# Shifted start columns for the hidden and normalised-activation tiles, and the stick-breaking attention pair rewritten to handle both heads together

A Trainium2 kernel in Tile, reviewed for correctness before it was run.

## The reference

~~~python
import jax, jax.numpy as jnp
from jax import lax
import numpy as np
D_MODEL = 2048
BATCH = 1
SEQ = 256
DEPTH = 2
CHUNK = 64
N_EVEN = (DEPTH + 1) // 2
N_ODD = DEPTH // 2
SB_HEAD_DIM = 64
SB_WIDTH = D_MODEL // 2
SB_HEADS = SB_WIDTH // SB_HEAD_DIM
SB_BLOCK = 128
RW_HEAD_DIM = 64
RW_WIDTH = D_MODEL // 2
RW_HEADS = RW_WIDTH // RW_HEAD_DIM
DECAY_LORA = 64
ICL_LORA = 64
GATE_LORA = 160
LNX_EPS = 64e-5
RW_SHIFT_WIDTH = 3 * RW_WIDTH + DECAY_LORA + ICL_LORA + GATE_LORA
EVEN_IN_WIDTH = 3 * SB_WIDTH + RW_SHIFT_WIDTH
EVEN_OUT_WIDTH = SB_WIDTH + RW_WIDTH
SGU_WIDTH = D_MODEL
SGU_GROUPS = 8
SGU_BLOCK = 128
LN_EPS = 1e-5
FFN_HIDDEN = 4 * D_MODEL
RMS_EPS = 1e-6
kernel_name = "hybrid_stickbreak_rwkv7_sgu_stream_encoder"
F32 = jnp.float32
def rms_norm(x, g):
    x32 = x.astype(F32)
    y = x32 * lax.rsqrt(jnp.mean(x32 * x32, axis=-1, keepdims=True) + RMS_EPS)
    return (y * g.astype(F32)).astype(x.dtype)
def token_shift(z, mu):
    prev = jnp.pad(z[:, :-1], ((0, 0), (1, 0), (0, 0)))
    return z + (prev - z) * mu
def stick_breaking_attention(q, k, v):
    T, Dh = q.shape[2], q.shape[3]
    scale = Dh ** -0.5
    outs = []
    for blk in range(T // SB_BLOCK):
        q0 = blk * SB_BLOCK
        kv_len = q0 + SB_BLOCK
        qb = q[:, :, q0:kv_len].astype(F32)
        kb = k[:, :, :kv_len].astype(F32)
        vb = v[:, :, :kv_len].astype(F32)
        z = jnp.einsum('bhtd,bhsd->bhts', qb, kb) * scale
        t_pos = q0 + jnp.arange(SB_BLOCK)
        s_pos = jnp.arange(kv_len)
        visible = s_pos[None, :] < t_pos[:, None]
        log_keep = jnp.where(visible, jax.nn.log_sigmoid(-z), 0.0)
        tail = lax.cumsum(log_keep, axis=3, reverse=True)
        tail_excl = jnp.concatenate([tail[..., 1:], jnp.zeros_like(tail[..., :1])], axis=-1)
        w = jnp.where(visible, jnp.exp(jax.nn.log_sigmoid(z) + tail_excl), 0.0)
        outs.append(jnp.einsum('bhts,bhsd->bhtd', w, vb))
    return jnp.concatenate(outs, axis=2).astype(q.dtype)
def rwkv7_time_mix(zb, mu, w_up, w0, a_up, a0, g_up, k_k, k_a, r_k, lnx_w, lnx_b):
    B, T, _ = zb.shape
    zs = token_shift(zb, mu)
    idx = [RW_WIDTH, 2 * RW_WIDTH, 3 * RW_WIDTH, 3 * RW_WIDTH + DECAY_LORA,
           3 * RW_WIDTH + DECAY_LORA + ICL_LORA]
    r, k, v, xw, xa, xg = jnp.split(zs, idx, axis=-1)
    w_log = -jax.nn.softplus(-(w0 + jnp.tanh(xw) @ w_up).astype(F32)) - 0.5
    decay = jnp.exp(-jnp.exp(w_log))
    a = jax.nn.sigmoid((a0 + xa @ a_up).astype(F32))
    g = jax.nn.sigmoid(xg) @ g_up
    def heads(t):
        return t.reshape(B, T, RW_HEADS, RW_HEAD_DIM)
    r32 = r.astype(F32)
    k32 = k.astype(F32)
    v32 = heads(v.astype(F32))
    kk = heads(k32 * k_k.astype(F32))
    kk = kk / jnp.maximum(jnp.sqrt(jnp.sum(kk * kk, axis=-1, keepdims=True)), 1e-12)
    k_mod = heads(k32 * (1.0 + (a - 1.0) * k_a.astype(F32)))
    r_h = heads(r32)
    a_h = heads(a)
    w_h = heads(decay)
    def step(S, inp):
        r_t, w_t, k_t, v_t, kk_t, a_t = inp
        sa = jnp.einsum('bhvk,bhk->bhv', S, -kk_t)
        S = (S * w_t[:, :, None, :] + sa[..., None] * (kk_t * a_t)[:, :, None, :]
             + v_t[..., None] * k_t[:, :, None, :])
        y = jnp.einsum('bhvk,bhk->bhv', S, r_t)
        return S, y
    xs = tuple(jnp.moveaxis(t, 1, 0) for t in (r_h, w_h, k_mod, v32, kk, a_h))
    S0 = jnp.zeros((B, RW_HEADS, RW_HEAD_DIM, RW_HEAD_DIM), F32)
    _, y = lax.scan(step, S0, xs)
    y = jnp.moveaxis(y, 0, 1)
    mean = jnp.mean(y, axis=-1, keepdims=True)
    var = jnp.mean(jnp.square(y - mean), axis=-1, keepdims=True)
    y = ((y - mean) * lax.rsqrt(var + LNX_EPS)).reshape(B, T, RW_WIDTH)
    y = y * lnx_w.astype(F32) + lnx_b.astype(F32)
    bonus = jnp.sum(r_h * k_mod * r_k.astype(F32), axis=-1, keepdims=True) * v32
    y = (y + bonus.reshape(B, T, RW_WIDTH)) * g.astype(F32)
    return y.astype(zb.dtype)
def even_mixer(h, w_in, mu, w_up, w0, a_up, a0, g_up, k_k, k_a, r_k, lnx_w, lnx_b, w_out):
    B, T, _ = h.shape
    z = h @ w_in
    z_sb, z_rw = z[..., :3 * SB_WIDTH], z[..., 3 * SB_WIDTH:]
    q, k, v = jnp.split(z_sb, 3, axis=-1)
    def sb_heads(t):
        return t.reshape(B, T, SB_HEADS, SB_HEAD_DIM).transpose(0, 2, 1, 3)
    o_sb = stick_breaking_attention(sb_heads(q), sb_heads(k), sb_heads(v))
    o_sb = o_sb.transpose(0, 2, 1, 3).reshape(B, T, SB_WIDTH)
    o_rw = rwkv7_time_mix(z_rw, mu, w_up, w0, a_up, a0, g_up, k_k, k_a, r_k, lnx_w, lnx_b)
    return jnp.concatenate([o_sb.astype(h.dtype), o_rw.astype(h.dtype)], axis=-1) @ w_out
def odd_mixer(h, w_in, ln_g, ln_b, w_s, b_s, w_out):
    B, T, _ = h.shape
    zc = jax.nn.gelu(h @ w_in, approximate=False)
    u, v = jnp.split(zc, 2, axis=-1)
    v32 = v.astype(F32)
    mean = jnp.mean(v32, axis=-1, keepdims=True)
    var = jnp.mean(jnp.square(v32 - mean), axis=-1, keepdims=True)
    v32 = (v32 - mean) * lax.rsqrt(var + LN_EPS) * ln_g.astype(F32) + ln_b.astype(F32)
    nb = T // SGU_BLOCK
    v32 = v32.reshape(B, nb, SGU_BLOCK, SGU_GROUPS, SGU_WIDTH // SGU_GROUPS)
    chunk_id = jnp.arange(SGU_BLOCK) // CHUNK
    mask = chunk_id[None, :] <= chunk_id[:, None]
    ws = jnp.where(mask[None], w_s.astype(F32), 0.0)
    mixed = jnp.einsum('gts,bnsgc->bntgc', ws, v32) + b_s.astype(F32).T[None, None, :, :, None]
    y = u * mixed.reshape(B, T, SGU_WIDTH).astype(u.dtype)
    return y @ w_out
def squared_relu_mlp(h, w1, w2):
    return jnp.square(jax.nn.relu(h @ w1)) @ w2
def setup_inputs(seed: int = 0) -> dict:
    key = jax.random.key(seed)
    ks = jax.random.split(key, 32)
    n = jax.random.normal
    D = D_MODEL
    inp = {}
    inp["x"] = n(ks[0], (BATCH, SEQ, D), F32)
    inp["norm_mix"] = 1.0 + 0.02 * n(ks[1], (DEPTH, D), F32)
    inp["norm_ffn"] = 1.0 + 0.02 * n(ks[2], (DEPTH, D), F32)
    inp["norm_final"] = 1.0 + 0.02 * n(ks[3], (D,), F32)
    inp["even_w_in"] = n(ks[4], (N_EVEN, D, EVEN_IN_WIDTH), F32) * D ** -0.5
    inp["even_mu"] = jax.random.uniform(ks[5], (N_EVEN, RW_SHIFT_WIDTH), F32)
    inp["even_w_up"] = n(ks[6], (N_EVEN, DECAY_LORA, RW_WIDTH), F32) * 0.5 * DECAY_LORA ** -0.5
    inp["even_w0"] = 0.5 * n(ks[7], (N_EVEN, RW_WIDTH), F32)
    inp["even_a_up"] = n(ks[8], (N_EVEN, ICL_LORA, RW_WIDTH), F32) * ICL_LORA ** -0.5
    inp["even_a0"] = 0.1 * n(ks[9], (N_EVEN, RW_WIDTH), F32)
    inp["even_g_up"] = n(ks[10], (N_EVEN, GATE_LORA, RW_WIDTH), F32) * GATE_LORA ** -0.5
    inp["even_k_k"] = 0.85 + 0.02 * n(ks[11], (N_EVEN, RW_WIDTH), F32)
    inp["even_k_a"] = 1.0 + 0.02 * n(ks[12], (N_EVEN, RW_WIDTH), F32)
    inp["even_r_k"] = 0.1 * n(ks[13], (N_EVEN, RW_HEADS, RW_HEAD_DIM), F32)
    inp["even_lnx_w"] = 1.0 + 0.02 * n(ks[14], (N_EVEN, RW_WIDTH), F32)
    inp["even_lnx_b"] = 0.02 * n(ks[15], (N_EVEN, RW_WIDTH), F32)
    inp["even_w_out"] = n(ks[16], (N_EVEN, EVEN_OUT_WIDTH, D), F32) * EVEN_OUT_WIDTH ** -0.5
    inp["odd_w_in"] = n(ks[17], (N_ODD, D, 2 * SGU_WIDTH), F32) * D ** -0.5
    inp["odd_ln_g"] = 1.0 + 0.02 * n(ks[18], (N_ODD, SGU_WIDTH), F32)
    inp["odd_ln_b"] = 0.02 * n(ks[19], (N_ODD, SGU_WIDTH), F32)
    inp["odd_w_s"] = n(ks[20], (N_ODD, SGU_GROUPS, SGU_BLOCK, SGU_BLOCK), F32) * SGU_BLOCK ** -0.5
    inp["odd_b_s"] = 1.0 + 0.1 * n(ks[21], (N_ODD, SGU_GROUPS, SGU_BLOCK), F32)
    inp["odd_w_out"] = n(ks[22], (N_ODD, SGU_WIDTH, D), F32) * SGU_WIDTH ** -0.5
    inp["ffn_w1"] = n(ks[23], (DEPTH, D, FFN_HIDDEN), F32) * D ** -0.5
    inp["ffn_w2"] = n(ks[24], (DEPTH, FFN_HIDDEN, D), F32) * FFN_HIDDEN ** -0.5
    return inp
def reference(x, norm_mix, norm_ffn, norm_final,
              even_w_in, even_mu, even_w_up, even_w0, even_a_up, even_a0, even_g_up,
              even_k_k, even_k_a, even_r_k, even_lnx_w, even_lnx_b, even_w_out,
              odd_w_in, odd_ln_g, odd_ln_b, odd_w_s, odd_b_s, odd_w_out,
              ffn_w1, ffn_w2):
    for layer in range(DEPTH):
        i = layer // 2
        h = rms_norm(x, norm_mix[layer])
        if layer % 2 == 0:
            mix = even_mixer(h, even_w_in[i], even_mu[i], even_w_up[i], even_w0[i],
                             even_a_up[i], even_a0[i], even_g_up[i], even_k_k[i],
                             even_k_a[i], even_r_k[i], even_lnx_w[i], even_lnx_b[i],
                             even_w_out[i])
        else:
            mix = odd_mixer(h, odd_w_in[i], odd_ln_g[i], odd_ln_b[i], odd_w_s[i],
                            odd_b_s[i], odd_w_out[i])
        x = x + mix.astype(x.dtype)
        h = rms_norm(x, norm_ffn[layer])
        x = x + squared_relu_mlp(h, ffn_w1[layer], ffn_w2[layer]).astype(x.dtype)
    return rms_norm(x, norm_final)
_first_inputs = setup_inputs
def setup_inputs(seed=0):
    import zlib
    import numpy as np
    out = dict(_first_inputs(seed))
    spreads = {}
    factors = {'norm_final': 8.629,
     'even_a0': 2.956,
     'even_k_k': 64.0,
     'even_k_a': 5.86,
     'even_lnx_w': 7.496,
     'even_lnx_b': 7.319,
     'odd_ln_g': 28.636,
     'odd_ln_b': 28.449,
     'norm_ffn': 4.388,
     'odd_b_s': 4.65}
    for name, (base, spread) in spreads.items():
        noise = np.random.default_rng([zlib.crc32(name.encode()), seed]).standard_normal(out[name].shape)
        drawn = base * np.exp(spread * noise) if base else spread * noise
        out[name] = __import__('jax').numpy.asarray(drawn.astype(out[name].dtype))
    for name, factor in factors.items():
        out[name] = (out[name] * factor).astype(out[name].dtype)
    return out
_narrow_inputs = setup_inputs
def setup_inputs(seed=0):
    out = dict(_narrow_inputs(seed))
    wider = {'norm_final': 3.32, 'even_k_k': 8.94, 'odd_ln_g': 5.34, 'odd_ln_b': 5.42, 'odd_b_s': 5.53}
    for name, times in wider.items():
        mean = out[name].mean()
        out[name] = (mean + times * (out[name] - mean)).astype(out[name].dtype)
    return out
_drawn_inputs = setup_inputs
def setup_inputs(seed=0):
    import zlib
    import numpy as np
    out = dict(_drawn_inputs(seed))
    spreads = {}
    factors = {}
    for name, (base, spread) in spreads.items():
        noise = np.random.default_rng([zlib.crc32(name.encode()), seed]).standard_normal(out[name].shape)
        drawn = base * np.exp(spread * noise) if base else spread * noise
        out[name] = __import__('jax').numpy.asarray(drawn.astype(out[name].dtype))
    for name, factor in factors.items():
        out[name] = (out[name] * factor).astype(out[name].dtype)
    return out
~~~

## The kernel before

This version passed the check below.

Parts that the change does not touch are left out, as marked.

~~~python
from contextlib import ExitStack
import numpy as np
import concourse.bass as bass
import concourse.tile as tile
from concourse import mybir
F32 = mybir.dt.float32
F32R = mybir.dt.float32r
I32 = mybir.dt.int32
AF = mybir.ActivationFunctionType
ALU = mybir.AluOpType
AX = mybir.AxisListType
P = 128
T = 256
D = 2048
KT = D // P
HID = 4 * D
SBW = 1024
RWW = 1024
RW0 = 3 * SBW
NPAIR = 8
C = 64
NCH = T // C
KG = 2
NKG = KT // KG
NW = 512
RMS_EPS = 1e-6
LN_EPS = 1e-5
LNX_EPS = 64e-5
HALF_DECAY = 0.5 * float(np.exp(-0.5))
CENTRE = float(np.exp(-HALF_DECAY * (C // 2)))
HB = C // 2
LEVELS = (2, 4, 8, 16)
_CONST_PARTS = [
    ("ident", 128), ("bones", 128), ("mask2", 128),
    ("id32", HB), ("pair", C), ("lvl", HB * len(LEVELS)), ("reset", NCH * (C + 1)), ("ramp", C + 1),
]
CONST_OFF = {}
# ... lines 38 to 41 left out
NCONST = _o
def make_consts():
# ... lines 44 to 49 left out
    f = np.arange(C)
    put("ident", np.eye(P))
    put("bones", (p[:, None] // C == p[None, :] // C).astype(np.float32))
    strict = (q[:, None] < f[None, :]).astype(np.float32)
# ... lines 54 to 64 left out
    put("ramp", np.broadcast_to(np.arange(C + 1) - C // 2, (P, C + 1)).astype(np.float32))
    return c
PARAM_ROWS = {}
_PARAM_LIST = [
    ("norm_mix", 32), ("pad", 96), ("norm_ffn", 32), ("even_mu", 27), ("even_w0", 8), ("even_a0", 8),
    ("even_k_k", 8), ("even_k_a", 8), ("even_r_k", 8), ("even_lnx_w", 8), ("even_lnx_b", 8),
]
_o = 0
for _n, _w in _PARAM_LIST:
    if _o < P < _o + _w:
        _o = P
    PARAM_ROWS[_n] = _o
    _o += _w
NPROW = (_o + P - 1) // P
NPROWS = NPROW * P
DEEP = 5
ROT_ALL = "gggmmmll"
ROT_TWO = "gggmmm"
W_PK, W_RS, W_YN = 2, 8, 4
class Net:
    def __init__(self, ctx, tc, aps):
        self.ctx, self.tc, self.nc, self.aps = ctx, tc, tc.nc, aps
        nc = self.nc
        pool = lambda name, bufs, **kw: ctx.enter_context(tc.tile_pool(name=name, bufs=bufs, **kw))
        self.cp = pool("const", 1)
        self.xp = pool("res", 1)
        self.hp = pool("hid", 16)
        self.wp = pool("wts", 3)
        self.tp = pool("tmp", 3)
        self.pg = pool("psg", 3, space=bass.MemoryType.PSUM)
        self.pm = pool("psm", 3, space=bass.MemoryType.PSUM)
        self.pl = pool("psl", 2, space=bass.MemoryType.PSUM)
        self.bg = []
        self.done = set()
        self.tick = 0
# ... lines 100 to 104 left out
    def bank(self, name="m"):
        return self.pm.tile([P, 512], F32, name=name, tag="m")
    def tmp(self, name, cols=T, bufs=2, tag=None):
        kw = {"bufs": bufs, "tag": tag or name}
        return self.tp.tile([P, cols], F32, name=name, **kw)
    def load_consts(self):
        nc, a = self.nc, self.aps
        self.consts = self.cp.tile([P, NCONST], F32, name="consts")
        o1 = CONST_OFF["ident"][1]
        nc.scalar.dma_start(self.consts[:, 0:o1], a["consts"][:, 0:o1])
        self.cv = {n: self.consts[:, o:o + w] for n, (o, w) in CONST_OFF.items()}
        self.ident = self.cv["ident"]
        self.ones = self.cp.tile([P, P], F32, name="ones")
        nc.gpsimd.memset(self.ones, 1.0)
        self.xT = self.xp.tile([P, KT, T], F32, name="xT")
        prow = self.hp.tile([P, 512], F32, name="prow", tag="h")
        nc.gpsimd.memset(prow, 0.0)
        rows = [prow[:, i * P:(i + 1) * P] for i in range(NPROW)]
        def put(name, ap, n, w=P, q=nc.gpsimd):
            r0 = PARAM_ROWS[name]
            t, r = rows[r0 // P], r0 % P
            q.dma_start(t[r:r + n, 0:w], ap)
        put("norm_mix", a["norm_mix"].rearrange("l (k p) -> (l k) p", p=P), 32, q=nc.scalar)
        x = a["x"][0].rearrange("(b p) d -> p b d", p=P)
        self.xst = self.xp.tile([P, 2, 4, 6], F32, name="xst")
        self.xrow = []
        for g in range(4):
            self.xrow.append([])
            for b in range(2):
                t = self.hp.tile([P, 512], F32, name="xrow", tag="h")
                nc.sync.dma_start(t, x[:, b, g * 512:(g + 1) * 512])
                self.xrow[g].append(t)
        put("norm_ffn", a["norm_ffn"].rearrange("l (k p) -> (l k) p", p=P), 32)
        mu = a["even_mu"]
        put("even_mu", mu[0, 0:3328].rearrange("(k p) -> k p", p=P), 26)
        r = PARAM_ROWS["even_mu"] + 26
        nc.gpsimd.dma_start(rows[r // P][r % P:r % P + 1, 0:32], mu[0:1, 3328:3360])
        for n in ("w0", "a0", "k_k", "k_a", "lnx_w", "lnx_b"):
            put("even_" + n, a["even_" + n][0].rearrange("(k p) -> k p", p=P), 8)
        put("even_r_k", a["even_r_k"][0].rearrange("(k h) p -> k (h p)", h=2), 8)
        self.par = self.cp.tile([P, NPROWS], F32, name="par")
        self.prow = rows
    def params_transpose(self, i):
        nc = self.nc
        ps = self.bank("ps_par")
        nc.tensor.transpose(ps[:, 0:P], self.prow[i], self.ident)
        nc.vector.tensor_copy(self.par[:, i * P:(i + 1) * P], ps[:, 0:P])
    def pcol(self, name, k):
        c = PARAM_ROWS[name] + k
        return self.par[:, c:c + 1]
    def load_x(self, g):
        nc = self.nc
        for kk in range(0, 4, 2):
            ps = self.bank("ps_x")
            for j in range(2):
                for b in range(2):
                    nc.tensor.transpose(
                        ps[:, j * T + b * P:j * T + (b + 1) * P],
                        self.xrow[g][b][:, (kk + j) * P:(kk + j + 1) * P], self.ident)
            k = g * 4 + kk
            for j in range(2):
                self.norm_tile(k + j, stats=False, src=ps[:, j * T:(j + 1) * T])
            nc.scalar.copy(self.xT[:, k:k + 2], ps.rearrange("p (a t) -> p a t", a=2))
        for b in range(2):
            nc.vector.bn_stats(self.xst[:, b, g], self.xrow[g][b])
    def first_stats(self):
        nc = self.nc
        for i in range(1, NPROW):
            self.params_transpose(i)
        m = self.xp.tile([P, 2], F32, name="mcol")
        mv = self.xp.tile([P, 2, 2], F32, name="mv0")
        for b in range(2):
            nc.vector.bn_aggr(mv[:, b], self.xst[:, b])
        nc.vector.tensor_tensor(m, mv[:, :, 0], mv[:, :, 0], op=ALU.mult)
        nc.vector.scalar_tensor_tensor(m, m, RMS_EPS, mv[:, :, 1], op0=ALU.add, op1=ALU.add)
        self.rcol = self.xp.tile([P, 2], F32, name="rcol")
        q = self.xp.tile([P, 2], F32, name="rcq")
        self.rsqrt(self.rcol, m, q)
        ps = self.bank("ps_rr")
        for b in range(2):
            dg = self.tmp("comb")
            nc.vector.tensor_scalar(dg[:, 0:P], self.ident, self.rcol[:, b:b + 1], None, op0=ALU.mult)
            nc.tensor.matmul(ps[:, b * P:(b + 1) * P], self.ones, dg[:, 0:P], start=True, stop=True)
        self.rrow = self.xp.tile([P, T], F32, name="rrow")
        nc.vector.tensor_copy(self.rrow, ps[:, 0:T])
    def new_norm(self, name, layer):
        self.xg = self.xp.tile([P, KT, 2 * T], F32R, name="xg")
        self.acc = self.xp.tile([P, T], F32, name="acc")
        self.gname, self.glayer = name, layer
    def norm_tile(self, k, stats=True, src=None):
        nc = self.nc
        g = self.pcol(self.gname, self.glayer * KT + k)
        x = self.xT[:, k] if src is None else src
        hi = self.xg[:, k, 0:T]
        nc.scalar.activation(hi, x, AF.Copy, scale=g)
        nc.vector.scalar_tensor_tensor(self.xg[:, k, T:2 * T], x, g, self.xg.bitcast(F32)[:, k, 0:T],
                                       op0=ALU.mult, op1=ALU.subtract)
        if not stats:
            return
        if k == 0:
            nc.gpsimd.tensor_tensor(self.acc, x, x, op=ALU.mult)
        else:
            sq = self.tmp("sq", bufs=2)
            nc.gpsimd.tensor_tensor(sq, x, x, op=ALU.mult)
            nc.gpsimd.tensor_tensor(self.acc, self.acc, sq, op=ALU.add)
    def mean_sq(self):
        nc = self.nc
        ps = self.bank("ps_ms")
        nc.tensor.matmul(ps[:, 0:T], self.ones, self.acc, start=True, stop=True)
        m = self.tmp("hr", bufs=2)
        nc.vector.tensor_scalar(m, ps[:, 0:T], 1.0 / D, RMS_EPS, op0=ALU.mult, op1=ALU.add)
        return m
    def mean_sq_col(self):
        nc = self.nc
        ps = self.bank("ps_mc")
        for b in range(2):
            nc.tensor.matmul(ps[:, b:b + 1], self.acc[:, b * P:(b + 1) * P], self.ones[:, 0:1], start=True, stop=True)
        m = self.xp.tile([P, 2], F32, name="mcol")
        nc.vector.tensor_scalar(m, ps[:, 0:2], 1.0 / D, RMS_EPS, op0=ALU.mult, op1=ALU.add)
        return m
    def rsqrt(self, out, m, q):
        nc = self.nc
# ... lines 227 to 240 left out
    def rstd_row(self):
        m = self.mean_sq()
        r = self.xp.tile([P, T], F32, name="rrow")
# ... lines 244 to 246 left out
    def rstd_col(self):
        m = self.mean_sq_col()
        r = self.xp.tile([P, 2], F32, name="rcol")
        q = self.xp.tile([P, 2], F32, name="rcq")
        self.rsqrt(r, m, q)
        return r
    def weights(self, w, rows0, kg, segs, ks, dst=None):
# ... lines 254 to 257 left out
        if self.deep is None or self.nraw < 3:
            raw = full(self.wp.tile([P, KG, NW], F32, name="raw", bufs=3))
        else:
            raw = full(self.deep.tile([P, KG, NW], F32, name="rawd", bufs=DEEP))
# ... lines 262 to 273 left out
        if dst is None:
            hi = full(self.wp.tile([P, KG, NW], F32R, name="hi"))
            lo = full(self.wp.tile([P, KG, NW], F32R, name="lo"))
# ... lines 277 to 281 left out
    def banks(self, n):
        out = []
        for _ in range(n):
            kind = self.rot[self.nb % len(self.rot)]
            self.nb += 1
            if kind == "g":
                out.append(self.pg.tile([P, 512], F32, name="g"))
            elif kind == "m":
                out.append(self.bank("gm"))
            else:
                out.append(self.pl.tile([P, 512], F32, name="gl", tag="py"))
# ... lines 293 to 303 left out
    def run(self, gen, steps=None):
        while steps is None or steps > 0:
# ... lines 306 to 308 left out
            if steps:
                steps -= 1
    def gemm_a(self, *args, **kw):
        self.run(self.gemm_a_steps(*args, **kw))
    def gemm_b(self, *args, **kw):
        self.run(self.gemm_b_steps(*args, **kw))
    def gemm_n(self, *args, **kw):
        self.run(self.gemm_n_steps(*args, **kw))
    def gemm_a_steps(self, w, rows0, segs, widths, opnd, evac, kgs=tuple(range(NKG)), pre=None):
# ... lines 318 to 389 left out
    def combine(self, ps, rows=P, out=None):
        nc = self.nc
        t = self.tmp("cross", bufs=2)
        nc.scalar.copy(t[0:rows], ps[0:rows, T:2 * T])
        a = self.tmp("comb") if out is None else out
        nc.vector.tensor_tensor(a[0:rows], ps[0:rows, 0:T], t[0:rows], op=ALU.add)
        return a
    def split(self, h, src):
        nc = self.nc
        nc.scalar.copy(h[:, 0:T], src)
        nc.vector.tensor_tensor(h[:, T:2 * T], src, h.bitcast(F32)[:, 0:T], op=ALU.subtract)
    def add_residual(self, w, kgs, opnd, narrow=False):
        nc = self.nc
        def part(k0, n):
            def evac(i, ps):
                k = k0 + i
                a = ps if narrow else self.combine(ps)
                nc.vector.tensor_tensor(self.xT[:, k], self.xT[:, k], a, op=ALU.add)
                self.norm_tile(k)
            steps = self.gemm_n_steps if narrow else self.gemm_a_steps
            if n == 2:
                return steps(w, 0, [(k0 * P, n * P)], [P] * n, opnd, evac, (2, 3, 0, 1), kg_size=2 * KG)
            return steps(w, 0, [(k0 * P, n * P)], [P] * n, opnd, evac, kgs)
        if narrow:
            first, second = part(0, 4), part(4, 2)
# ... lines 415 to 418 left out
            for k0, n in ((6, 4), (10, 4), (14, 2)):
                self.run(part(k0, n))
        else:
            for k0 in range(0, KT, 4):
                self.run(part(k0, 4))
    def ffn(self, layer, last):
        nc = self.nc
        w1, w2 = self.aps["ffn_w1"][layer], self.aps["ffn_w2"][layer]
        xg = self.xg
        inv = self.xp.tile([P, 2 if last else T], F32, name="invc" if last else "inv")
        def stats():
            nc.vector.reciprocal(inv, self.mean_sq_col() if last else self.mean_sq())
            if last:
                self.to_tokens()
        for q in range(4):
            hs = [self.hp.tile([P, 2 * T], F32R, name="h") for _ in range(KT)]
            for c in range(4):
                def evac(n, ps):
                    a = self.combine(ps)
                    h = self.tmp("hr", bufs=2)
                    nc.vector.scalar_tensor_tensor(h, a, 0.0, a, op0=ALU.max, op1=ALU.mult)
                    self.split(hs[c * 4 + n], h)
                self.gemm_a(w1, 0, [(q * D + c * NW, NW)], [P] * 4, lambda k: xg[:, k], evac,
                            pre=stats if q == 0 and c == 0 else None)
            if last:
                for c in range(4):
                    def evac(b, ps, c0=c * NW, cols=NW):
                        xv = self.xtok[:, b, c0:c0 + cols]
# ... lines 447 to 449 left out
                    if q == 3 and c == 3:
                        self.gemm_last(w2, q * D, c * NW, lambda k: hs[k], evac)
                    else:
                        self.gemm_b(w2, q * D, c * NW, lambda k: hs[k], evac)
                continue
            if q == 3:
                self.new_norm("norm_mix", layer + 1)
            for c in range(4):
                def evac(n, ps):
                    k = c * 4 + n
                    a = self.combine(ps)
                    if q < 3:
                        nc.gpsimd.tensor_tensor(a, a, inv, op=ALU.mult)
                        nc.gpsimd.tensor_tensor(self.xT[:, k], self.xT[:, k], a, op=ALU.add)
                    else:
                        nc.vector.tensor_tensor(a, a, inv, op=ALU.mult)
                        nc.vector.tensor_tensor(self.xT[:, k], self.xT[:, k], a, op=ALU.add)
                        self.norm_tile(k)
                self.gemm_a(w2, q * D, [(c * NW, NW)], [P] * 4, lambda k: hs[k], evac)
    def gemm_last(self, w, rows0, c0, opnd, evac):
        nc = self.nc
        ps = self.banks(4)
        keep = self.xp.tile([P, 4, 2, KG, NW], F32R, name="keepw", tag="xg")
        wts = []
        for kg in range(NKG):
            ks = list(range(kg * KG, (kg + 1) * KG))
            dst = None
            if kg < 4:
                dst = keep[:, kg, 0], keep[:, kg, 1]
            elif kg == 4:
                dst = [self.fp.tile([P, KG, NW], F32R, name=f"keep{i}") for i in range(2)]
            wts.append(self.weights(w, rows0, kg, [(c0, NW)], ks, dst))
        half = NW // 2
        for b in range(2):
# ... lines 484 to 495 left out
    def to_tokens(self):
        nc = self.nc
        self.fp = self.ctx.enter_context(self.tc.tile_pool(name="fin", bufs=1))
        self.xtok = self.fp.tile([P, 2, D], F32, name="xtok")
        self.gfin = self.fp.tile([P, D], F32, name="gfin")
        nc.scalar.dma_start(self.gfin, self.aps["norm_final"].partition_broadcast(P))
        self.fss = self.fp.tile([P, 2, 2 * D // NW], F32, name="fss")
# ... lines 503 to 509 left out
    def final_chunk(self, b, c0, cols):
        nc = self.nc
        xv = self.xtok[:, b, c0:c0 + cols]
        sq = self.fp.tile([P, NW], F32, name="fsq", bufs=2)
# ... lines 514 to 517 left out
    def final_out(self, b, c1):
# ... lines 519 to 521 left out
        col = lambda name: self.fp.tile([P, 1], F32, name=f"{name}{b}")
# ... lines 523 to 537 left out
    def odd_mixer(self):
        nc, a = self.nc, self.aps
        w_in = a["odd_w_in"][0]
        with self.tc.tile_pool(name="odd", bufs=1) as op:
            xg = self.xg
            def stats():
                self.rcol = self.rstd_col()
                self.rrow = self.rstd_row()
            wsn = op.tile([P, 8, P], F32, name="wsn")
            nc.scalar.dma_start(wsn, a["odd_w_s"][0].rearrange("g t s -> t g s"))
            nc.gpsimd.memset(wsn[0:C, :, C:P], 0.0)
            wsT = op.tile([P, 8, P], F32, name="wsT")
            for g0 in range(0, 8, 4):
                ps = self.bank("ps_ws")
                for g in range(4):
                    nc.tensor.transpose(ps[:, g * P:(g + 1) * P], wsn[:, g0 + g], self.ident)
                nc.scalar.copy(wsT[:, g0:g0 + 4], ps.rearrange("p (g t) -> p g t", g=4))
            lng = op.tile([P, D], F32, name="lng")
            nc.scalar.dma_start(lng, a["odd_ln_g"][0].partition_broadcast(P))
            lnb = op.tile([P, D], F32, name="lnb")
            nc.scalar.dma_start(lnb, a["odd_ln_b"][0].partition_broadcast(P))
            bsb = op.tile([P, 8, P], F32, name="bsb")
            nc.scalar.dma_start(bsb, a["odd_b_s"][0].rearrange("g t -> (g t)").partition_broadcast(P).rearrange("p (g t) -> p g t", g=8))
            vt = op.tile([P, 2, D], F32, name="vt")
            st = op.tile([P, 2, 4, 6], F32, name="st")
            for c in range(4):
                def evac(b, ps):
                    v = vt[:, b, c * NW:(c + 1) * NW]
                    nc.scalar.activation(v, ps, AF.Gelu, scale=self.rcol[:, b:b + 1])
                    nc.vector.bn_stats(st[:, b, c], v)
                self.gemm_b(w_in, 0, D + c * NW, lambda k: xg[:, k], evac, pre=stats if c == 0 else None)
            def layer_norm():
                mv = op.tile([P, 2, 2], F32, name="mv")
                rs = op.tile([P, 2], F32, name="lnr")
                rq = op.tile([P, 2], F32, name="lnq")
                ve = op.tile([P, 2], F32, name="lnv")
                for b in range(2):
                    nc.vector.bn_aggr(mv[:, b], st[:, b])
                nc.vector.tensor_scalar(ve, mv[:, :, 1], LN_EPS, None, op0=ALU.add)
                self.rsqrt(rs, ve, rq)
                yield
                for c in range(4):
                    for b in range(2):
                        s = slice(c * NW, (c + 1) * NW)
                        v = vt[:, b, s]
                        nc.vector.tensor_scalar(v, v, mv[:, b, 0:1], rs[:, b:b + 1], op0=ALU.subtract, op1=ALU.mult)
                        nc.gpsimd.tensor_tensor(v, v, lng[:, s], op=ALU.mult)
                        yield
                        nc.vector.tensor_tensor(v, v, lnb[:, s], op=ALU.add)
            ys = [self.hp.tile([P, 2 * T], F32R, name="h") for _ in range(KT)]
            two = lambda t: t.rearrange("p (b t) -> p b t", b=2)
            def mix(c, us):
                for k in range(c * 4, c * 4 + 4):
                    pm = self.pl.tile([P, 512], F32, name="ps_mix", tag="py")
                    for b in range(2):
                        nc.tensor.matmul(pm[:, b * P:(b + 1) * P], vt[:, b, k * P:(k + 1) * P], wsT[:, k // 2],
                                         start=True, stop=True)
                    yield
                    y = self.tmp("hr", bufs=2)
                    nc.vector.tensor_tensor(two(y), two(pm[:, 0:T]), bsb[:, k // 2].unsqueeze(1).broadcast_to([P, 2, P]), op=ALU.add)
                    nc.vector.tensor_tensor(y, y, us[k % 4], op=ALU.mult)
                    self.split(ys[k], y)
                    self.done.add(("y", k))
                    yield
            self.rot = ROT_TWO
            self.bg.append((layer_norm(), 7, "ln"))
            for c in range(4):
                us = []
                def evac(n, ps):
                    u = op.tile([P, T], F32, name="u", bufs=6)
                    nc.vector.tensor_tensor(u, ps, self.rrow, op=ALU.mult)
                    nc.scalar.activation(u, u, AF.Gelu)
                    us.append(u)
                self.gemm_n(w_in, 0, [(c * NW, NW)], [P] * 4, lambda k: xg[:, k], evac)
                self.bg.append((mix(c, us), 3 if c < 3 else 1, ("u", c)))
            def opnd(k):
                self.need(("y", k))
                return ys[k]
            self.new_norm("norm_ffn", 1)
            self.add_residual(a["odd_w_out"][0], tuple(range(NKG)), opnd)
            self.rot = ROT_ALL
    def even_mixer(self):
        nc, a = self.nc, self.aps
        w_in = a["even_w_in"][0]
        with self.tc.tile_pool(name="mix", bufs=1) as mp:
            self.mp = mp
            self.new_norm("norm_mix", 0)
            xg = self.xg
            opnd = lambda k: xg[:, k]
            ys = [self.hp.tile([P, 2 * T], F32R, name="h") for _ in range(KT)]
            self.dup = mp.tile([P, 2, T], F32R, name="dup")
            self.fold = [(mp.tile([P, NCH, 2, C], F32, name=f"Td{i}"), mp.tile([P, NCH, 4, C], F32, name=f"RBT{i}"))
                         for i in range(2)]
            for pair in self.fold:
                for t in pair:
                    nc.vector.memset(t, 0.0)
            self.rest = mp.tile([P, T], F32R, name="rest")
            self.sg = mp.tile([P, 2 * T], F32R, name="sg")
            self.sg3 = mp.tile([P, T], F32R, name="sg3")
            LO, HI = slice(0, C), slice(C, P)
            zl = []
            def evac_lora(n, ps):
                zl.append(self.rw_z(ps, 32 if n == 2 else P))
            def lora_in():
                rows = [P, P, 32]
# ... lines 643 to 649 left out
                for i, own in enumerate((LO, HI)):
                    for dst in (LO, HI):
                        nc.scalar.copy(self.dup[dst, i], s[0][own])
                yield
                yield
                yield
                yield
                nc.scalar.activation(s[1], s[1], AF.Sigmoid)
                nc.scalar.activation(s[2][0:32], s[2][0:32], AF.Sigmoid)
                for i, own in enumerate((LO, HI)):
                    nc.vector.tensor_tensor(self.rest[own], s[0][own], f[own, i], op=ALU.subtract)
                for r in (0, 32):
                    nc.scalar.copy(self.sg3[r:r + 32], s[2][0:32])
                nc.scalar.copy(self.sg[:, 0:T], s[1])
                yield
                yield
# ... lines 666 to 673 left out
            self.run(lora)
            self.bg.append((lora_in(), 1, "lora"))
            o1 = CONST_OFF["ident"][1]
            nc.sync.dma_start(self.consts[:, o1:], a["consts"][:, o1:])
            def pvec(name, mul, add, src):
                t = mp.tile([P, 8], F32, name=name)
                c = PARAM_ROWS[src]
                nc.vector.tensor_scalar(t, self.par[:, c:c + 8], mul, add, op0=ALU.mult, op1=ALU.add)
                return t
            self.hka = pvec("hka", 0.5, 0.0, "even_k_a")
            self.oka = pvec("oka", -0.5, 1.0, "even_k_a")
            self.hw0 = pvec("hw0", 0.5, 0.0, "even_w0")
            self.ha0 = pvec("ha0", 0.5, 0.0, "even_a0")
            vt = mp.tile([P, 2, SBW], F32, name="vt")
            def value(c):
                def evac_v(b, ps):
                    nc.vector.tensor_scalar(vt[:, b, c * NW:(c + 1) * NW], ps, self.rcol[:, b:b + 1], None, op0=ALU.mult)
                self.gemm_b(w_in, 0, 2 * SBW + c * NW, opnd, evac_v)
            def rw(j):
# ... lines 693 to 695 left out
                self.gemm_n(w_in, 0, [(RW0 + n * RWW + j * P, P) for n in range(3)], [P] * 3, opnd, evac_rkv)
                self.bg.append((self.rwkv_pair(j, zs, ys[8 + j]), 1, 8 + j))
            def sb(j):
                qk = [None] * 2
                def evac_qk(n, ps):
                    z = ps
                    o = mp.tile([P, T], F32, name="qk", tag="zs", bufs=6)
                    if n == 0:
                        nc.vector.tensor_tensor(o, z, self.rrow, op=ALU.mult)
                    else:
                        nc.vector.tensor_tensor(o, z[:, ::-1], self.rrow[:, ::-1], op=ALU.mult)
                    qk[n] = o
                self.gemm_n(w_in, 0, [(j * P, P), (SBW + j * P, P)], [P] * 2, opnd, evac_qk)
                self.bg.append((self.sb_pair(j, qk[0], qk[1], vt, ys[j]), 2, j))
            for j in range(NPAIR):
                rw(j)
                if j < 2:
                    value(j)
                else:
                    sb(j - 2)
            sb(NPAIR - 2)
            sb(NPAIR - 1)
            def opnd_y(k):
                self.need(k)
                return ys[k]
            self.new_norm("norm_ffn", 0)
            self.add_residual(a["even_w_out"][0], (4, 5, 0, 6, 1, 7, 2, 3), opnd_y, narrow=True)
    def rw_z(self, ps, rows):
        nc = self.nc
        z = self.mp.tile([P, T + 1], F32, name="z", bufs=3)
        nc.gpsimd.memset(z[:, 0:1], 0.0)
        nc.vector.tensor_tensor(z[0:rows, 1:T + 1], ps[0:rows], self.rrow[0:rows], op=ALU.mult)
        return z
    def shift_sub(self, z, rows):
        s = self.mp.tile([P, T], F32, name="zs", bufs=6)
        self.nc.gpsimd.tensor_tensor(s[0:rows], z[0:rows, 0:T], z[0:rows, 1:T + 1], op=ALU.subtract)
        return s
    def shift_mix(self, s, z, mu, rows):
        self.nc.vector.scalar_tensor_tensor(s[0:rows], s[0:rows], mu[0:rows], z[0:rows, 1:T + 1], op0=ALU.mult, op1=ALU.add)
    def shift(self, z, mu, rows):
        s = self.shift_sub(z, rows)
        self.shift_mix(s, z, mu, rows)
        return s
    def rwkv_pair(self, j, rkv, y_out):
        nc, a, mp, cv = self.nc, self.aps, self.mp, self.cv
        mt = lambda name, cols=T, bufs=1: mp.tile([P, cols], F32, name=name, bufs=bufs)
        st = lambda name, cols=T: mp.tile([P, cols], F32, name=name, tag="s1", bufs=8)
        ch = lambda t: t.rearrange("p (c t) -> p c t", c=NCH)
        cols = slice(j * P, (j + 1) * P)
        H = [slice(0, C), slice(C, P)]
        W1 = C + 1
        r, k, v = [self.shift_sub(z, P) for z in rkv]
        raw = mt("lw", 3 * P)
        part = lambda t, i: t[:, i * P:(i + 1) * P]
        LOW = [slice(0, 32), slice(32, 64), slice(64, 96)]
        nc.sync.dma_start(part(raw, 0)[H[0]], a["even_w_up"][0][:, cols])
# ... lines 752 to 754 left out
        up = mp.tile([P, 5 * P], F32R, name="up", bufs=1)
        upf = up.bitcast(F32)
        for i, dst, rows in ((0, 0, H[0]), (0, 1, H[1]), (1, 2, slice(0, P)), (2, 3, LOW[0])):
            nc.scalar.copy(part(up, dst)[rows], part(raw, i)[rows])
        nc.gpsimd.tensor_copy(part(up, 3)[LOW[2]], part(raw, 2)[LOW[0]])
# ... lines 760 to 793 left out
        E = mt("E", NCH * W1)
# ... lines 795 to 816 left out
        G = [(H[0], H[1], 0), (H[1], H[0], 1)]
        Z = mp.tile([P, 2, NCH, 2, C], F32, name="Z", bufs=2)
        BK = mp.tile([P, NCH, 2, C], F32, name="BK", bufs=2)
# ... lines 820 to 832 left out
        A = self.tmp("A", bufs=2, tag="comb")
# ... lines 834 to 859 left out
        SV = mp.tile([P, NCH, 2, C], F32, name="SV", bufs=2)
# ... lines 861 to 868 left out
        N = NCH * HB
# ... lines 870 to 877 left out
        Y = mt("Y", N, 2)
# ... lines 879 to 881 left out
        X = mt("X", N, 2)
        nc.vector.transpose(X, Y)
        for i in range(len(LEVELS)):
# ... lines 885 to 900 left out
            X = Xn
            Y = mt("Y", N, 2)
# ... lines 903 to 928 left out
        pa = self.pl.tile([P, 512], F32, name="pa4", tag="py")
        pc = self.pl.tile([P, 512], F32, name="pc4", tag="py")
# ... lines 931 to 933 left out
        xs = mp.tile([P, NCH, 2, C], F32, name="xs", bufs=2)
        for c in range(NCH):
# ... lines 936 to 952 left out
            if c < NCH - 1:
                for g, o, h in G:
                    if c == 0:
                        nc.vector.tensor_scalar(SV[g, 1, h], pc4[g, 0, h], q[g], None, op0=ALU.mult)
                    else:
                        nc.vector.scalar_tensor_tensor(SV[g, c + 1, h], pc4[g, c, h], q[g], sq[g], op0=ALU.mult, op1=ALU.add)
                yield
# ... lines 960 to 983 left out
        for h in range(2):
            for e in range(2):
                own = H[1 - h]
                nc.gpsimd.tensor_tensor(ynv[H[e], :, h], ycv[own, :, e], rsv[own, :, e:e + 1].broadcast_to([C, 2, C]), op=ALU.mult)
        for _ in range(W_YN):
            yield
        pt = self.bank("pyt")
        for b in range(2):
            nc.tensor.transpose(pt[:, b * P:(b + 1) * P], yn[:, b * P:(b + 1) * P], self.ident)
        yield
        yf = st("yf")
        nc.scalar.activation(yf, pt[:, 0:T], AF.Identity, bias=self.pcol("even_lnx_b", j), scale=self.pcol("even_lnx_w", j))
        nc.vector.tensor_tensor(yf, yf, bv, op=ALU.add)
        nc.vector.tensor_tensor(yf, yf, gate, op=ALU.mult)
        self.split(y_out, yf)
    def sb_pair(self, j, q, k, vt, y_out):
        nc, mp, cv = self.nc, self.mp, self.cv
        po = self.pl.tile([P, 512], F32, name="po", tag="py")
        for hh in range(2):
            h = slice(hh * C, (hh + 1) * C)
            pz = self.bank("pz")
            nc.tensor.matmul(pz[:, 0:P], q[h, 0:P], k[h, P:2 * P], start=True, stop=True)
            nc.tensor.matmul(pz[:, P:3 * P], q[h, P:2 * P], k[h], start=True, stop=True)
            yield
            keep = mp.tile([P, 3 * P], F32, name="keep", tag="kw", bufs=2)
            nc.scalar.activation(keep, pz[:, 0:3 * P], AF.Sigmoid, scale=-0.125)
            beta = mp.tile([P, 3 * P], F32, name="beta", bufs=1)
            nc.scalar.activation(beta, pz[:, 0:3 * P], AF.Sigmoid, scale=0.125)
            yield
            kd = keep[:, 0:2 * P].rearrange("p (b i) -> p b i", b=2)
            nc.gpsimd.affine_select(kd, kd, pattern=[[0, 2], [1, P]], base=-P, channel_multiplier=1,
                                    compare_op=ALU.is_ge, fill=1.0)
            bd = beta[:, 0:2 * P].rearrange("p (b i) -> p b i", b=2)
            nc.gpsimd.affine_select(bd, bd, pattern=[[0, 2], [1, P]], base=-P, channel_multiplier=1,
                                    compare_op=ALU.is_ge, fill=0.0)
            yield
            cp = mp.tile([P, 386], F32, name="cprod", bufs=1)
            nc.gpsimd.memset(cp[:, 0:1], 1.0)
            nc.gpsimd.memset(cp[:, P + 1:P + 2], 1.0)
            for i0, i1, o0 in ((0, P, 1), (P, 3 * P, P + 2)):
                nc.vector.tensor_tensor_scan(cp[:, o0:o0 + i1 - i0], keep[:, i0:i1], keep[:, i0:i1], 1.0,
                                             op0=ALU.mult, op1=ALU.min)
            yield
            w = mp.tile([P, 3 * P], F32, name="wts", tag="kw", bufs=2)
            nc.vector.tensor_tensor(w[:, 0:P], beta[:, P - 1::-1], cp[:, P - 1::-1], op=ALU.mult)
            nc.vector.tensor_tensor(w[:, P:3 * P], beta[:, 3 * P - 1:P - 1:-1], cp[:, 3 * P:P:-1], op=ALU.mult)
            yield
            pt = self.bank("pwt")
            for i in range(3):
                nc.tensor.transpose(pt[:, i * P:(i + 1) * P], w[:, i * P:(i + 1) * P], self.ident)
            wT = mp.tile([P, 3 * P], F32, name="wT", bufs=1)
            nc.scalar.copy(wT, pt[:, 0:3 * P])
            yield
            f = slice(j * P + hh * C, j * P + (hh + 1) * C)
            nc.tensor.matmul(po[h, 0:T], vt[:, 0, f], wT[:, 0:T], start=True, stop=False)
            nc.tensor.matmul(po[h, P:T], vt[:, 1, f], wT[:, T:T + P], start=False, stop=True)
        self.split(y_out, po[:, 0:T])
def build(tc, aps, out):
    with ExitStack() as ctx:
        n = Net(ctx, tc, aps)
        n.out = out
        n.params_transpose(0)
        n.even_mixer()
        n.rot = ROT_ALL
        n.deep = ctx.enter_context(tc.tile_pool(name="deep", bufs=1))
        for _ in range(DEEP):
            t = n.deep.tile([P, KG, NW], F32, name="rawd", bufs=DEEP)
            tc.nc.gpsimd.tensor_copy(t[:, 0, 0:1], n.xT[:, KT - 1, 0:1])
        n.ffn(0, False)
        n.odd_mixer()
        n.ffn(1, True)
INS = (
    "x", "norm_mix", "norm_ffn", "norm_final", "even_w_in", "even_mu", "even_w_up", "even_w0", "even_a_up",
    "even_a0", "even_g_up", "even_k_k", "even_k_a", "even_r_k", "even_lnx_w", "even_lnx_b", "even_w_out",
    "odd_w_in", "odd_ln_g", "odd_ln_b", "odd_w_s", "odd_b_s", "odd_w_out", "ffn_w1", "ffn_w2",
)
def kernel(**inputs):
    import concourse.bacc as bacc
    from concourse.bass_utils import run_bass_kernel_spmd
    nc = bacc.Bacc("TRN2", target_bir_lowering=False, num_devices=1, dynamic_dma_scratch_size=8192)
    arrays = {n: np.ascontiguousarray(inputs[n]) for n in INS}
    arrays["consts"] = make_consts()
    aps = {n: nc.dram_tensor(n, a.shape, mybir.dt.from_np(a.dtype), kind="ExternalInput").ap() for n, a in arrays.items()}
    out = nc.dram_tensor("out", (T, D), F32, kind="ExternalOutput").ap()
    with tile.TileContext(nc) as tc:
        build(tc, aps, out)
    r = run_bass_kernel_spmd(nc, [arrays], core_ids=[0])
    return r.results[0]["out"].reshape(1, T, D)
~~~

## The change

The change gives the hidden tiles and the normalised-activation buffer 32 spare columns, so that each use can start at its own column offset while its shape stays the same. It also rewrites `sb_pair` so that the two heads of a pair go through scores, sigmoids, masks, scans, weights, transposes and value products side by side. Masks and weight products cover both heads in one instruction. `keep` is reused for the weights and `beta` for their transposes, and the output bank is taken only at the end; the background period goes from 2 to 3 to suit the smaller number of steps.

~~~diff
--- before.py
+++ after.py
@@ -77,8 +77,9 @@
     _o += _w
 NPROW = (_o + P - 1) // P
 NPROWS = NPROW * P
 DEEP = 5
+XG_START = {("norm_mix", 0): 8, ("norm_ffn", 0): 24, ("norm_mix", 1): 8, ("norm_ffn", 1): 24}
 ROT_ALL = "gggmmmll"
 ROT_TWO = "gggmmm"
 W_PK, W_RS, W_YN = 2, 8, 4
 class Net:
@@ -116,9 +117,9 @@
         self.ident = self.cv["ident"]
         self.ones = self.cp.tile([P, P], F32, name="ones")
         nc.gpsimd.memset(self.ones, 1.0)
         self.xT = self.xp.tile([P, KT, T], F32, name="xT")
-        prow = self.hp.tile([P, 512], F32, name="prow", tag="h")
+        prow = self.hp.tile([P, 544], F32, name="prow", tag="h")[:, 0:512]
         nc.gpsimd.memset(prow, 0.0)
         rows = [prow[:, i * P:(i + 1) * P] for i in range(NPROW)]
         def put(name, ap, n, w=P, q=nc.gpsimd):
             r0 = PARAM_ROWS[name]
@@ -130,9 +131,9 @@
         self.xrow = []
         for g in range(4):
             self.xrow.append([])
             for b in range(2):
-                t = self.hp.tile([P, 512], F32, name="xrow", tag="h")
+                t = self.hp.tile([P, 544], F32, name="xrow", tag="h")[:, 0:512]
                 nc.sync.dma_start(t, x[:, b, g * 512:(g + 1) * 512])
                 self.xrow[g].append(t)
         put("norm_ffn", a["norm_ffn"].rearrange("l (k p) -> (l k) p", p=P), 32)
         mu = a["even_mu"]
@@ -186,10 +187,14 @@
             nc.vector.tensor_scalar(dg[:, 0:P], self.ident, self.rcol[:, b:b + 1], None, op0=ALU.mult)
             nc.tensor.matmul(ps[:, b * P:(b + 1) * P], self.ones, dg[:, 0:P], start=True, stop=True)
         self.rrow = self.xp.tile([P, T], F32, name="rrow")
         nc.vector.tensor_copy(self.rrow, ps[:, 0:T])
+    def htile(self, o):
+        return self.hp.tile([P, 2 * T + 32], F32R, name="h")[:, o:o + 2 * T]
     def new_norm(self, name, layer):
-        self.xg = self.xp.tile([P, KT, 2 * T], F32R, name="xg")
+        buf = self.xp.tile([P, KT * 2 * T + 32], F32R, name="xg")
+        o = XG_START[name, layer]
+        self.xg = buf[:, o:o + KT * 2 * T].rearrange("p (k t) -> p k t", k=KT)
         self.acc = self.xp.tile([P, T], F32, name="acc")
         self.gname, self.glayer = name, layer
     def norm_tile(self, k, stats=True, src=None):
         nc = self.nc
@@ -430,9 +435,9 @@
             nc.vector.reciprocal(inv, self.mean_sq_col() if last else self.mean_sq())
             if last:
                 self.to_tokens()
         for q in range(4):
-            hs = [self.hp.tile([P, 2 * T], F32R, name="h") for _ in range(KT)]
+            hs = [self.htile(0 if last else 16) for _ in range(KT)]
             for c in range(4):
                 def evac(n, ps):
                     a = self.combine(ps)
                     h = self.tmp("hr", bufs=2)
@@ -583,9 +588,9 @@
                         nc.vector.tensor_scalar(v, v, mv[:, b, 0:1], rs[:, b:b + 1], op0=ALU.subtract, op1=ALU.mult)
                         nc.gpsimd.tensor_tensor(v, v, lng[:, s], op=ALU.mult)
                         yield
                         nc.vector.tensor_tensor(v, v, lnb[:, s], op=ALU.add)
-            ys = [self.hp.tile([P, 2 * T], F32R, name="h") for _ in range(KT)]
+            ys = [self.htile(0) for _ in range(KT)]
             two = lambda t: t.rearrange("p (b t) -> p b t", b=2)
             def mix(c, us):
                 for k in range(c * 4, c * 4 + 4):
                     pm = self.pl.tile([P, 512], F32, name="ps_mix", tag="py")
@@ -623,9 +628,9 @@
             self.mp = mp
             self.new_norm("norm_mix", 0)
             xg = self.xg
             opnd = lambda k: xg[:, k]
-            ys = [self.hp.tile([P, 2 * T], F32R, name="h") for _ in range(KT)]
+            ys = [self.htile(0) for _ in range(KT)]
             self.dup = mp.tile([P, 2, T], F32R, name="dup")
             self.fold = [(mp.tile([P, NCH, 2, C], F32, name=f"Td{i}"), mp.tile([P, NCH, 4, C], F32, name=f"RBT{i}"))
                          for i in range(2)]
             for pair in self.fold:
@@ -705,9 +710,9 @@
                     else:
                         nc.vector.tensor_tensor(o, z[:, ::-1], self.rrow[:, ::-1], op=ALU.mult)
                     qk[n] = o
                 self.gemm_n(w_in, 0, [(j * P, P), (SBW + j * P, P)], [P] * 2, opnd, evac_qk)
-                self.bg.append((self.sb_pair(j, qk[0], qk[1], vt, ys[j]), 2, j))
+                self.bg.append((self.sb_pair(j, qk[0], qk[1], vt, ys[j]), 3, j))
             for j in range(NPAIR):
                 rw(j)
                 if j < 2:
                     value(j)
@@ -997,47 +1002,53 @@
         nc.vector.tensor_tensor(yf, yf, gate, op=ALU.mult)
         self.split(y_out, yf)
     def sb_pair(self, j, q, k, vt, y_out):
         nc, mp, cv = self.nc, self.mp, self.cv
-        po = self.pl.tile([P, 512], F32, name="po", tag="py")
-        for hh in range(2):
-            h = slice(hh * C, (hh + 1) * C)
-            pz = self.bank("pz")
-            nc.tensor.matmul(pz[:, 0:P], q[h, 0:P], k[h, P:2 * P], start=True, stop=True)
-            nc.tensor.matmul(pz[:, P:3 * P], q[h, P:2 * P], k[h], start=True, stop=True)
-            yield
-            keep = mp.tile([P, 3 * P], F32, name="keep", tag="kw", bufs=2)
-            nc.scalar.activation(keep, pz[:, 0:3 * P], AF.Sigmoid, scale=-0.125)
-            beta = mp.tile([P, 3 * P], F32, name="beta", bufs=1)
-            nc.scalar.activation(beta, pz[:, 0:3 * P], AF.Sigmoid, scale=0.125)
-            yield
-            kd = keep[:, 0:2 * P].rearrange("p (b i) -> p b i", b=2)
-            nc.gpsimd.affine_select(kd, kd, pattern=[[0, 2], [1, P]], base=-P, channel_multiplier=1,
-                                    compare_op=ALU.is_ge, fill=1.0)
-            bd = beta[:, 0:2 * P].rearrange("p (b i) -> p b i", b=2)
-            nc.gpsimd.affine_select(bd, bd, pattern=[[0, 2], [1, P]], base=-P, channel_multiplier=1,
-                                    compare_op=ALU.is_ge, fill=0.0)
-            yield
-            cp = mp.tile([P, 386], F32, name="cprod", bufs=1)
-            nc.gpsimd.memset(cp[:, 0:1], 1.0)
-            nc.gpsimd.memset(cp[:, P + 1:P + 2], 1.0)
-            for i0, i1, o0 in ((0, P, 1), (P, 3 * P, P + 2)):
-                nc.vector.tensor_tensor_scan(cp[:, o0:o0 + i1 - i0], keep[:, i0:i1], keep[:, i0:i1], 1.0,
+        H = [slice(0, C), slice(C, P)]
+        B3 = 3 * P
+        both = lambda name: mp.tile([P, 2, B3], F32, name=name, bufs=1)
+        pz = [self.bank("pz") for _ in range(2)]
+        for h in range(2):
+            nc.tensor.matmul(pz[h][:, 0:P], q[H[h], 0:P], k[H[h], P:2 * P], start=True, stop=True)
+        for h in range(2):
+            nc.tensor.matmul(pz[h][:, P:B3], q[H[h], P:2 * P], k[H[h]], start=True, stop=True)
+        yield
+        keep, beta = both("keep"), both("beta")
+        for h in range(2):
+            nc.scalar.activation(keep[:, h], pz[h][:, 0:B3], AF.Sigmoid, scale=-0.125)
+            nc.scalar.activation(beta[:, h], pz[h][:, 0:B3], AF.Sigmoid, scale=0.125)
+        yield
+        for t, fill in ((keep, 1.0), (beta, 0.0)):
+            d = t[:, :, 0:2 * P].rearrange("p h (b i) -> p h b i", b=2)
+            nc.gpsimd.affine_select(d, d, pattern=[[0, 2], [0, 2], [1, P]], base=-P, channel_multiplier=1,
+                                    compare_op=ALU.is_ge, fill=fill)
+        yield
+        cp = mp.tile([P, 2, 386], F32, name="cprod", bufs=1)
+        nc.gpsimd.memset(cp[:, :, 0:1], 1.0)
+        nc.gpsimd.memset(cp[:, :, P + 1:P + 2], 1.0)
+        for h in range(2):
+            for i0, i1, o0 in ((0, P, 1), (P, B3, P + 2)):
+                nc.vector.tensor_tensor_scan(cp[:, h, o0:o0 + i1 - i0], keep[:, h, i0:i1], keep[:, h, i0:i1], 1.0,
                                              op0=ALU.mult, op1=ALU.min)
             yield
-            w = mp.tile([P, 3 * P], F32, name="wts", tag="kw", bufs=2)
-            nc.vector.tensor_tensor(w[:, 0:P], beta[:, P - 1::-1], cp[:, P - 1::-1], op=ALU.mult)
-            nc.vector.tensor_tensor(w[:, P:3 * P], beta[:, 3 * P - 1:P - 1:-1], cp[:, 3 * P:P:-1], op=ALU.mult)
-            yield
+        w = keep
+        nc.vector.tensor_tensor(w[:, :, 0:P], beta[:, :, P - 1::-1], cp[:, :, P - 1::-1], op=ALU.mult)
+        nc.vector.tensor_tensor(w[:, :, P:B3], beta[:, :, B3 - 1:P - 1:-1], cp[:, :, B3:P:-1], op=ALU.mult)
+        yield
+        wT = beta
+        for h in range(2):
             pt = self.bank("pwt")
             for i in range(3):
-                nc.tensor.transpose(pt[:, i * P:(i + 1) * P], w[:, i * P:(i + 1) * P], self.ident)
-            wT = mp.tile([P, 3 * P], F32, name="wT", bufs=1)
-            nc.scalar.copy(wT, pt[:, 0:3 * P])
-            yield
-            f = slice(j * P + hh * C, j * P + (hh + 1) * C)
-            nc.tensor.matmul(po[h, 0:T], vt[:, 0, f], wT[:, 0:T], start=True, stop=False)
-            nc.tensor.matmul(po[h, P:T], vt[:, 1, f], wT[:, T:T + P], start=False, stop=True)
+                nc.tensor.transpose(pt[:, i * P:(i + 1) * P], w[:, h, i * P:(i + 1) * P], self.ident)
+            nc.scalar.copy(wT[:, h], pt[:, 0:B3])
+            yield
+        yield
+        po = self.pl.tile([P, 512], F32, name="po", tag="py")
+        f = [slice(j * P + h * C, j * P + (h + 1) * C) for h in range(2)]
+        for h in range(2):
+            nc.tensor.matmul(po[H[h], 0:T], vt[:, 0, f[h]], wT[:, h, 0:T], start=True, stop=False)
+        for h in range(2):
+            nc.tensor.matmul(po[H[h], P:T], vt[:, 1, f[h]], wT[:, h, T:B3], start=False, stop=True)
         self.split(y_out, po[:, 0:T])
 def build(tc, aps, out):
     with ExitStack() as ctx:
         n = Net(ctx, tc, aps)
~~~

## The check

The check is the build for the chip, then a run in the instruction-level simulator with its race detector on. The run must end, and the outputs must be finite and agree with the reference within bounds. The ways it can end:

A. it passes
B. a data race: two accesses to the same memory (SBUF, PSUM or DRAM) that nothing orders, a PSUM bank conflict among them
C. a semaphore race: a wait that different increments can meet, or an increment or clear that is not ordered with a wait and can change what the wait sees
D. deadlock or hang: instructions wait on each other for ever, whether the build finds the cycle, the simulator stops, or the run times out
E. NaN or inf turns up in an output or on the way
F. wrong values: finite, but they differ from the reference by more than the check allows
G. a read of memory that was never written or still holds another tile's data, or an access out of bounds
H. the build refuses the kernel: no space, an operand or instruction that the hardware rules do not allow, or a check of the builder such as low-precision accumulation
I. the chip stops the program with an error

## The review, before the run

**SBUF space.**
- The 16 `h` slots grow from 2048 to 2176 bytes, which adds 2048 in all. `xg` grows by 128.
- In `mix`, the old `kw` ×2, `beta`, `cprod` and `wT` took about 7.7 KB. The new `keep`, `beta` and `cprod` take about 9.2 KB.
- The total growth is about 3.7 KB per partition.
- Summing the visible tiles of the even phase gives about 219 KB. With the 8 KiB scratch, about 221 KB is available.
- The margin is thin, and some allocations may sit in the lines left out.

**Offsets.**
- The largest `xg` start is 24, and 24 + 8192 ≤ 8224. `htile` goes to 16 + 512 ≤ 544.
- The four `new_norm` calls match the four keys of `XG_START`. The last FFN takes `continue` before it could ask for layer 2.
- `keepw` under tag `xg` needs 8192 columns and fits.
- `prow` and `xrow` are written and read only in 0:512, so the spare columns are never read.
- `bitcast(F32)` now acts on a slice, but it keeps the element size.

**PSUM tag `m` (3 slots).**
- `pz` now takes two slots at once. Both are released by the four sigmoids of the next step, which need only the `keep` and `beta` slots (bufs=1).
- If a second pair started early, its two `pz` banks would wait for the first pair's `keep` and `beta`. The first pair's two `pwt` banks would then share the one remaining slot.
- That still drains. It would stop only with a third pair queued, or if `rwkv_pair` holds one `m` bank while asking for another.
- The new generator has 9 yields, so 10 steps at period 3, or about 30 ticks. The old one had 13 steps at period 2, or 26.
- The tick count per GEMM is in the lines left out. `layer_norm`, with 9 yields at period 7, appears sized for about 64 ticks per four-segment `gemm_n`. A two-segment one would then give about 32.
- On that reading, `sb(6)` and `sb(7)` do not overlap.

**PSUM tag `py`.** `po` is first written in the last step and drained there by `split`. It is held for less time than before and nothing circular runs through it.

**Written bits.**
- The two `po` groups are interleaved: start h0, start h1, accumulate h0, accumulate h1.
- h0 writes partitions 0–63 and h1 writes 64–127. Per the Trainium skill's PSUM page, a start clears bits only in the quadrants it writes, so h1's start leaves h0's bits set.
- Each score bank `pz[h]` receives only one row tile, and its two starts cover disjoint columns.

**Aliasing.**
- `w = keep`: the weight products read only `beta` and `cp`, and the scans that read `keep` come earlier in the trace.
- `wT = beta`: the copies come after both products have read `beta`.
- These are ordinary tile accesses, so Tile orders them.

**Indices.**
- `cp` is fully written for each head: 0, 1..128, 129, 130..385.
- The reversed reads `cp[:, :, P - 1::-1]` and `cp[:, :, B3:P:-1]` cover 127..0 and 384..129, the exclusive products. The `beta` ranges have matching lengths of 128 and 256.
- With k reversed, s = 127−i in the diagonal block. The condition `p + i − 128 ≥ 0` is therefore s < t. The extra `[0, 2]` pattern entry repeats it per head.
- `wT[:, h, T:B3]` is the third transposed block, as before.

**Operands.** `affine_select` gets three free dimensions and the products get 3-D reversed operands. All vector inputs start at partition 0. Scans remain 2-D per head.

**Numerics.** The arithmetic per element is the same as in the passing version, with no new division or logarithm.

**Least trusted place:** the SBUF total while `mix` is open, followed by the doubled `pz` in the three-slot `m` tag.

Chances: A 78%, B 2%, C 1%, D 7%, E 1%, F 3%, G 1%, H 7%, I 0%.

Forecast: A

## The result

The version passed the check. It also gave the right result on a Trainium2 chip.

## Which parts matter

Each of these was run through the same check:

- the change without its part at lines 120 to 134 (from `prow = self.hp.tile([P, 512], F32, name="prow", tag="h")`) of the kernel before: passed the check
- the change without its part at lines 709 to 1039 (from `self.bg.append((self.sb_pair(j, qk[0], qk[1], vt, ys[j]), 2, j))`) of the kernel before: passed the check

## Why

**Both heads' scores.** `pz = [self.bank("pz") for _ in range(2)]` gives each head its own PSUM bank. The first head contracts over partitions 0–63 and the second over 64–127, so these are two row tiles. The Trainium skill's "PSUM — Partial Sum Buffer" says that writes from different row tiles of one tiling mode into one bank and quadrant collide or give wrong sums. Separate banks keep clear of that. Inside one bank the two matmuls both start a group, on columns 0–127 and 128–383. The second start clears status bits but no data, and nothing accumulates there. Aiming both heads' first blocks at one bank would have been the slip (not run).

**Both heads' outputs.** The `po` matmuls run start h0, start h1, add h0, add h1. Head 0 writes partitions 0–63 and head 1 writes 64–127, which are whole quadrants, so head 1's start cannot clear head 0's bits before head 0 adds into columns 128–255. Had the two groups shared a quadrant on different columns, the second start would have cleared the first group's bits, and on the chip the first group's add would have overwritten its partial sum without an error (not run).

**Reused buffers.** `w = keep` is safe because the scans read `keep` before the products write it, and the products read only `beta` and `cp`. `wT = beta` is safe because both products have read `beta` before `nc.scalar.copy(wT[:, h], pt[:, 0:B3])` writes it. Tile derives those orders from the accesses. Writing the reversed product over `beta` itself would overwrite elements still to be read (not run).

**Scan indices.** Per head, `cp` holds ones at 0 and 129 and scan results at 1..128 and 130..385. The reversed reads cover 127..0 and 384..129, each one place before the inclusive result. Those are the exclusive products that the reference's `tail_excl` asks for. A read that started one place later would have included the element's own keep factor (not run).

**PSUM slots.** The `m` tag has three slots, and a pair now takes two for `pz`. The four sigmoids of the next step free them. The two `pwt` tiles come later and can take turns in one slot. `po` is first written in the last step and read there by `self.split(y_out, po[:, 0:T])`, so it holds its `py` slot only briefly. The build and the run both ended, so no slot cycle arose.

**Start columns.** The largest `xg` start is 24, and 24 + 8192 = 8216 fits in 8224. The largest `h` start is 16, and 16 + 512 = 528 fits in 544. All four `new_norm` calls have a key in `XG_START`. The spare columns are never read. A start above 32 would have run past the tile (not run).

**Parts left out.** With `prow` and `xrow` kept at 512 columns the check still passed. That fits the rule that tiles of one tag share slots of the largest size. With the old `sb_pair` and period 2 kept beside the new start columns, the check also passed. Neither part is needed for the pass.

**Not settled.** The exact free SBUF space is unknown, because some allocations are in lines left out. How many background steps fall inside each GEMM, and whether two stick-breaking pairs ever overlap, is not shown either. No run shows what the start columns or the two-head layout do for speed.

## On a chip

The check counts a PSUM bank conflict as a failure, but a simulator pass is not a chip run; the Trainium skill's "PSUM — Partial Sum Buffer" says that the chip does not guard the written bits and that collisions can give an error status and wrong data. Here a run on a Trainium2 chip is reported with the right result. Nothing shown tells how many chip runs were made or how fast they were.

## The review in hindsight

The forecast was right. The steps that carried it were the checks on the new interleaving: "h0 writes partitions 0–63 and h1 writes 64–127", the read-before-write order for `w = keep` and `wT = beta`, and the exclusive-product indices. Each was closed by a visible line, and the run bears them out together.

Two steps were weaker than they look. "Summing the visible tiles of the even phase gives about 219 KB" comes without its list of terms, so a reader cannot repeat it. The pass shows only that the tiles fit, not that the margin was as thin as stated. The growth of about 3.7 KB per partition, by contrast, follows from the printed shapes.

"On that reading, `sb(6)` and `sb(7)` do not overlap" rests on a tick count inferred from another generator's period, and the review marked it as such. The review's other argument for the `m` tag, that an early second pair would still drain through the one remaining slot, does not need that count, but it carries the two exceptions that the review names; the pass settles that no slot cycle arose here.

The score banks were covered in one line. The reason that two banks matter for two row tiles was left implicit.

## What to carry to other kernels

When two accumulation groups are interleaved in one PSUM bank, check that each group's start covers quadrants the other never writes, or that they use disjoint columns and only the first matmul issued there has a start; when two row tiles of one tiling mode may run together, check that they write different banks or quadrants. When a buffer is reused under a new name, list its last reader and its first new writer, above all where operands are read in reverse. When tiles of one tag are widened for a start offset, check that offset plus width fits, and count the growth over every slot of the tag.
